# A change to a kernel

A Trainium2 kernel in Tile. Each change is traced through the code before it is run; then its result is given, and at the end why.

## The inputs

From the reference program:

~~~python
D_MODEL = 2048
BATCH = 1
SEQ = 256
DEPTH = 2
CONV_DIM = 512
CONV_K = 3
MLA_HEADS = 8
QK_NOPE = 128
QK_ROPE = 64
QK_HEAD = QK_NOPE + QK_ROPE
V_DIM = 128
MLA_DIM = MLA_HEADS * V_DIM
Q_LORA = 512
KV_LORA = 256
ROPE_THETA = 10000.0
Q_BLOCK = 128
RWKV_HEADS = 8
RWKV_N = 64
RWKV_DIM = RWKV_HEADS * RWKV_N
DECAY_LORA = 64
A_LORA = 64
RWKV_SHIFT_SIZES = (RWKV_DIM, DECAY_LORA, RWKV_DIM, RWKV_DIM, A_LORA)
RWKV_SHIFT_DIM = 3 * RWKV_DIM + DECAY_LORA + A_LORA
RWKV_GN_EPS = 64e-5
MIX_DIM = CONV_DIM + MLA_DIM + RWKV_DIM
IN_SIZES = (CONV_DIM, CONV_DIM, CONV_DIM, CONV_DIM,
            Q_LORA, KV_LORA, QK_ROPE, MLA_DIM,
            RWKV_SHIFT_DIM, RWKV_DIM)
IN_TOTAL = sum(IN_SIZES)
LN_EPS = 1e-5
RMS_EPS = 1e-6
DEEPNORM_ALPHA = (2 * DEPTH) ** 0.25
DEEPNORM_BETA = (8 * DEPTH) ** -0.25
kernel_name = "hybrid_conv_mla_rwkv7_deepnorm"
_drawn_inputs = setup_inputs
def setup_inputs(seed: int = 0) -> dict:
    key = jax.random.key(seed)
    ks = jax.random.split(key, 24)
    n = lambda i, shape: jax.random.normal(ks[i], shape, jnp.float32)
    L = DEPTH
    x = n(0, (BATCH, SEQ, D_MODEL))
    positions = (jnp.arange(SEQ, dtype=jnp.int32)[None, :]
                 + jax.random.randint(ks[1], (BATCH, 1), 0, 4096, dtype=jnp.int32))
    return {
        "x": x,
        "positions": positions,
        "w_in": n(2, (L, D_MODEL, IN_TOTAL)) * D_MODEL ** -0.5,
        "conv_w": n(3, (L, CONV_K, CONV_DIM)) * CONV_K ** -0.5,
        "q_norm_g": 1.0 + 0.02 * n(4, (L, Q_LORA)),
        "w_uq": n(5, (L, Q_LORA, MLA_HEADS * QK_HEAD)) * Q_LORA ** -0.5,
        "kv_norm_g": 1.0 + 0.02 * n(6, (L, KV_LORA)),
        "w_ukv": n(7, (L, KV_LORA, MLA_HEADS * (QK_NOPE + V_DIM))) * KV_LORA ** -0.5,
        "rwkv_mu": jax.random.uniform(ks[8], (L, RWKV_SHIFT_DIM), jnp.float32),
        "rwkv_w0": 0.3 * n(9, (L, RWKV_DIM)),
        "rwkv_w2": n(10, (L, DECAY_LORA, RWKV_DIM)) * 0.5 * DECAY_LORA ** -0.5,
        "rwkv_a0": 0.3 * n(11, (L, RWKV_DIM)),
        "rwkv_a2": n(12, (L, A_LORA, RWKV_DIM)) * 0.5 * A_LORA ** -0.5,
        "rwkv_k_k": 0.85 + 0.05 * n(13, (L, RWKV_DIM)),
        "rwkv_k_a": 1.0 + 0.05 * n(14, (L, RWKV_DIM)),
        "rwkv_r_k": 0.1 * n(15, (L, RWKV_HEADS, RWKV_N)),
        "rwkv_gn_g": 1.0 + 0.02 * n(16, (L, RWKV_DIM)),
        "rwkv_gn_b": 0.02 * n(17, (L, RWKV_DIM)),
        "w_out": n(18, (L, MIX_DIM, D_MODEL)) * MIX_DIM ** -0.5 * DEEPNORM_BETA,
        "ln_g": 1.0 + 0.02 * n(19, (L, D_MODEL)),
        "ln_b": 0.02 * n(20, (L, D_MODEL)),
    }
def setup_inputs(seed=0):
    import zlib
    import numpy as np
    out = dict(_drawn_inputs(seed))
    spreads = {}
    factors = {'q_norm_g': 8.0,
     'kv_norm_g': 8.0,
     'rwkv_w0': 3.236,
     'rwkv_w2': 5.567,
     'rwkv_k_k': 8.0,
     'rwkv_k_a': 6.001,
     'rwkv_gn_g': 8.0,
     'rwkv_gn_b': 8.0}
    for name, (base, spread) in spreads.items():
        noise = np.random.default_rng([zlib.crc32(name.encode()), seed]).standard_normal(out[name].shape)
        drawn = base * np.exp(spread * noise) if base else spread * noise
        out[name] = __import__('jax').numpy.asarray(drawn.astype(out[name].dtype))
    for name, factor in factors.items():
        out[name] = (out[name] * factor).astype(out[name].dtype)
    return out
~~~

## The kernel

This version passes the check below. Parts that the changes do not touch are left out, as marked.

~~~python
import math
from contextlib import ExitStack
import numpy as np
import concourse.bass as bass
import concourse.tile as tile
from concourse import mybir
from concourse._compat import with_exitstack
F32 = mybir.dt.float32
F32R = mybir.dt.float32r
I32 = mybir.dt.int32
AF = mybir.ActivationFunctionType
ALU = mybir.AluOpType
AX = mybir.AxisListType
P = 128
D = 2048
S = 256
L = 2
NKC = D // P
N4 = 6
NC4 = 5
AHEAD = 1500
N8 = 9
HEADS = 8
ALPHA = float((2 * L) ** 0.25)
SCALE = float(192.0 ** -0.5)
KAPPA = float(math.exp(-0.5))
LN_EPS = 1e-5
RMS_EPS = 1e-6
GN_EPS = 64e-5
C_CB, C_CC, C_CH, C_CG = 0, 512, 1024, 1536
C_CQ, C_CKV, C_KPE, C_MG = 2048, 2560, 2816, 2880
C_R = 3904
C_WD = C_R + 512
C_K = C_WD + 64
C_V = C_K + 512
C_AD = C_V + 512
C_RG = C_AD + 64
Q_CONV, Q_QG, Q_KVG, Q_MUR, Q_MUWA, Q_MUK, Q_MUV = 0, 12, 16, 18, 22, 23, 27
Q_W0, Q_A0, Q_KK, Q_KA, Q_RK, Q_GNG, Q_GNB, Q_LNG, Q_LNB = 31, 35, 39, 43, 47, 51, 55, 59, 75
NQ = 91
K_ID, K_BONE, K_ONE, K_GM, K_CM, K_IF, K_SG, K_W = 0, 128, 256, 384, 512, 896, 897, 898
GROUPS = ["k", "r", "a", "v", "cc", "ch", "cb", "cg", "cq", "rg", "mg0", "mg1"]
COLS = {
# ... lines 44 to 48 left out
def constants():
    c = np.zeros((P, K_W), np.float32)
    i = np.arange(P)
    c[:, K_ID:K_ID + P] = np.eye(P)
    c[:, K_BONE:K_BONE + P] = (i[:, None] // 64) == (i[None, :] // 64)
    c[:, K_ONE:K_ONE + P] = 1.0
    s, t = i[:, None] % 64, np.arange(64)[None, :]
    c[:, K_GM:K_GM + 64] = s < t
    c[:, K_GM + 64:K_GM + 128] = s <= t
    caus = np.where(i[None, :] <= i[:, None], 0.0, -1e30)
    c[:, K_CM:K_CM + 128] = caus
    c[:, K_CM + 256:K_CM + 384] = caus
# ... lines 61 to 63 left out
    e = np.broadcast_to(np.eye(32, dtype=np.float32).reshape(1, 1024), (64, 1024))
    return c, e
def lay_out(inp):
    inp = {k: np.asarray(v) for k, v in inp.items()}
    idx = np.concatenate([np.arange(c, c + w) for g in GROUPS for c, w in COLS[g]])
    w = inp["w_in"][:, :, idx].reshape(L, NKC, P, len(GROUPS), 512)
    o = {"x": inp["x"], "positions": inp["positions"]}
    o["xT"] = inp["x"][0].T.reshape(NKC, P, S).transpose(1, 0, 2)
    o["w_in"] = w.transpose(0, 3, 2, 1, 4)
    o["w_out"] = inp["w_out"].reshape(L, NKC, P, 4, 512).transpose(0, 3, 2, 1, 4)
    q = inp["w_uq"].reshape(L, 4, P, 4, 2, 192)
# ... lines 75 to 81 left out
    o["par"] = np.concatenate([r.reshape(L, -1, P) for r in rows], 1).transpose(2, 0, 1)
    o["wa"] = np.concatenate([inp["rwkv_w2"], inp["rwkv_a2"]], 1)
    o["gb"] = np.stack([inp["ln_g"], inp["ln_b"]], 1)
    o["cst"], o["eye32"] = constants()
    return {k: np.ascontiguousarray(v) for k, v in o.items()}
@with_exitstack
def hybrid_layers(ctx: ExitStack, tc: tile.TileContext, x, positions, xT, w_in, w_out, w_uq, w_ukv, par, wa_in, gb_in,
                  cst, eye32, out, taps=None, depth=L):
    nc = tc.nc
    taps = taps or {}
    PSUM = bass.MemoryType.PSUM
    cp = ctx.enter_context(tc.tile_pool(name="cp", bufs=1))
    pp = ctx.enter_context(tc.tile_pool(name="pp", bufs=4, space=PSUM))
    pm = ctx.enter_context(tc.tile_pool(name="pm", bufs=4, space=PSUM))
    wr = ctx.enter_context(tc.tile_pool(name="wr", bufs=3))
    wh = ctx.enter_context(tc.tile_pool(name="wh", bufs=4))
    sl = ctx.enter_context(tc.tile_pool(name="sl", bufs=1))
    sm = ctx.enter_context(tc.tile_pool(name="sm", bufs=2))
    dr = ctx.enter_context(tc.tile_pool(name="dr", bufs=1, space=bass.MemoryType.DRAM))
    V, A, G, T = nc.vector, nc.scalar, nc.gpsimd, nc.tensor
    def tap(name, ap):
        if name in taps:
            nc.sync.dma_start(taps[name], ap)
    def after(inst, earlier):
        tc.add_manual_dep(inst.ins, earlier.ins.name,
                          mybir.DependencyInfo(mybir.DependencyClass.NoSync, mybir.DependencyReason.DATA),
                          reason="loads no earlier than needed")
    cs = cp.tile([P, K_W], F32, tag="cs", name="cs")
    first_cs = nc.gpsimd.dma_start(cs, cst)
    ident = cs[:, K_ID:K_ID + P]
    bones = cs[:, K_BONE:K_BONE + P]
    ones = cs[:, K_ONE:K_ONE + P]
    gmask = cs[:, K_GM:K_GM + P]
    def slot(tag, name, shape=(P, 4, S), bufs=1, dt=F32):
        return sl.tile(list(shape), dt, tag=tag, name=name, bufs=bufs)
    def s4(name, shape=(P, 4, S)):
        return slot("s4", name, shape, N4)
    def c4(name, shape=(P, 4, S), dt=F32):
        return slot("c4", name, shape, NC4, dt)
    def s8(name, shape=(P, 8, S), dt=F32):
        return slot("s8", name, shape, N8, dt)
    def pair(name):
        return s8(name, (P, 2, 4, S), F32R)
    hl = lambda tiles, kc: (tiles[kc // 4][:, 0, kc % 4, :], tiles[kc // 4][:, 1, kc % 4, :])
    hl2 = lambda tiles, kc: (tiles[kc // 4][:, 0, kc % 4:kc % 4 + 2, :], tiles[kc // 4][:, 1, kc % 4:kc % 4 + 2, :])
    def split_in(hi, lo, src):
        A.copy(hi, src)
        V.tensor_tensor(lo, src, hi.bitcast(F32), ALU.subtract)
    xres = x
    xs = [pair(f"x0_{g}") for g in range(4)]
    def load_x(k0, n):
        xt = c4(f"xt0_{k0}", (P, n, S))
        nc.sync.dma_start(xt, xT[:, k0:k0 + n, :])
        with tc.high_priority():
            for j in range(0, n, 2):
                m = min(2, n)
                t, at = xs[(k0 + j) // 4], (k0 + j) % 4
                split_in(t[:, 0, at:at + m, :], t[:, 1, at:at + m, :], xt[:, j:j + m, :])
    pars = cp.tile([P, L, NQ], F32, tag="pars", name="pars")
    first_par = nc.gpsimd.dma_start(pars, par)
    def load_params(l):
        pq = pars[:, l, :]
        pc = cp.tile([P, 29], F32, tag=f"pc{l}", name=f"pc{l}")
        V.tensor_scalar(pc[:, 0:13], pq[:, Q_MUR:Q_MUR + 13], -1.0, 1.0, ALU.mult, ALU.add)
        V.tensor_scalar(pc[:, 13:21], pq[:, Q_W0:Q_W0 + 8], 0.5, None, ALU.mult)
        V.tensor_scalar(pc[:, 21:25], pq[:, Q_KA:Q_KA + 4], 0.5, None, ALU.mult)
        V.tensor_scalar(pc[:, 25:29], pq[:, Q_KA:Q_KA + 4], -0.5, 1.0, ALU.mult, ALU.add)
        col = lambda j: pq[:, j:j + 1] if j < NQ else pc[:, j - NQ:j - NQ + 1]
        return dict(col=col, om=NQ - Q_MUR, hw=NQ + 13, ha=NQ + 17, hk=NQ + 21, ok=NQ + 25)
    posi = sm.tile([P, S], I32, tag="rs", name="posi", bufs=2)
    first_pos = nc.gpsimd.dma_start(posi, positions[0:1, :].to_broadcast([P, S]))
    cosT = cp.tile([P, S], F32, tag="cosT", name="cosT")
    sinT = cp.tile([P, S], F32, tag="sinT", name="sinT")
    def rope_tables():
        ang = sm.tile([P, S], F32, tag="rt", name="ang")
        nn = sm.tile([P, S], F32, tag="rt", name="nn")
        V.tensor_copy(ang, posi)
        V.tensor_scalar(ang, ang, cs[:, K_IF:K_IF + 1], None, ALU.mult)
        magic = 12582912.0
        V.tensor_scalar(nn, ang, float(np.float32(1.0 / (2 * math.pi))), magic, ALU.mult, ALU.add)
        V.tensor_scalar(nn, nn, magic, None, ALU.subtract)
        c1 = 6.28125
        c2 = float(np.float32(np.round((2 * math.pi - c1) * 2 ** 20) / 2 ** 20))
        c3 = float(np.float32(2 * math.pi - c1 - c2))
        for c in (c1, c2, c3):
            V.scalar_tensor_tensor(ang, nn, -c, ang, ALU.mult, ALU.add)
        lim = 3.1415925
        V.tensor_scalar(ang, ang, lim, -lim, ALU.min, ALU.max)
        A.activation(sinT, ang, AF.Sin, scale=cs[:, K_SG:K_SG + 1])
        V.scalar_tensor_tensor(nn, ang, -1.0, ang, ALU.mult, ALU.min)
        V.tensor_scalar(nn, nn, math.pi / 2, None, ALU.add)
        A.activation(cosT, nn, AF.Sin)
    running, done = [], set()
    def run(gen):
        running.append(gen)
    def tick(n=1):
        for _ in range(n):
            for g in list(running):
                if next(g, "end") == "end":
                    running.remove(g)
    def until(name):
        while name not in done:
            yield
    def finish(name):
        while name not in done:
            assert running
            tick()
    def split_w(raw, name):
        nk, n = raw.shape[1:]
        k = 1024 // n if n == 256 else 2
        hi = wh.tile([P, k, 1024 // k], F32R, tag="hi", name=f"hi_{name}")
        lo = wh.tile([P, k, 1024 // k], F32R, tag="lo", name=f"lo_{name}")
        with tc.high_priority(AHEAD):
            A.copy(hi[:, 0:nk, 0:n], raw)
            V.tensor_tensor(lo[:, 0:nk, 0:n], raw, hi[:, 0:nk, 0:n].bitcast(F32), ALU.subtract)
        return hi, lo
    def rsqrt(dst, src, scale, ep, shape, name):
        v = sm.tile([P] + shape, F32, tag="nv", name=f"nv_{name}", bufs=1)
        w = sm.tile([P] + shape, F32, tag="rt", name=f"nw_{name}")
        V.tensor_scalar(v, src, scale, ep, ALU.mult, ALU.add)
        A.activation(dst, v, AF.Sqrt)
        V.reciprocal(dst, dst)
        V.tensor_tensor(w, dst, dst, ALU.mult)
        V.scalar_tensor_tensor(w, w, -0.5, v, ALU.mult, ALU.mult)
        V.scalar_tensor_tensor(dst, w, 1.5, dst, ALU.add, ALU.mult)
    def inv_root(dst, v, shape, name):
        w = sm.tile([P] + shape, F32, tag="nr", name=f"nr_{name}")
        V.tensor_scalar(dst.bitcast(I32), v.bitcast(I32), -0.5, float(0x5F3759DF), ALU.mult, ALU.add)
        for _ in range(3):
            V.tensor_tensor(w, dst, dst, ALU.mult)
            V.scalar_tensor_tensor(w, w, -0.5, v, ALU.mult, ALU.mult)
            V.scalar_tensor_tensor(dst, w, 1.5, dst, ALU.add, ALU.mult)
    def mm3(o, lh, ll, rh, rl, first, last):
        m = T.matmul(o, lh, rh, start=first, stop=False, skip_group_check=True)
        T.matmul(o, lh, rl, start=False, stop=False, skip_group_check=True)
        T.matmul(o, ll, rh, start=False, stop=last, skip_group_check=True)
        return m
    def weights(src, n, k0, nk, name):
        raw = wr.tile([P, 4, n] if n < 512 else [P, 4, 512], F32, tag="raw", name=f"w_{name}")
        nc.sync.dma_start(raw[:, 0:nk], src[:, k0:k0 + nk, :])
        d = 4 if n == 256 else 2
        return [(k0 + k, split_w(raw[:, k:min(k + d, nk)], f"{name}_{k}")) for k in range(0, nk, d)]
    def in_group(l, xs, name):
        ps = [pp.tile([P, 2, S], F32, tag="acc", name=f"u_{name}{l}_{i}") for i in range(2)]
        first = l == 0 and name == GROUPS[0]
        steps = [(0, 1), (1, 1), (2, 2)] + [(k, 4) for k in (4, 8, 12)] if first else [(k, 4) for k in (0, 4, 8, 12)]
        for k0, step in steps:
            if first:
                load_x(k0, step)
            for k2, (hi, lo) in weights(w_in[l, GROUPS.index(name)], 512, k0, step, f"{name}{l}_{k0}"):
                for kc in range(k2, min(k2 + 2, k0 + step)):
                    k = kc - k2
                    for b in range(4):
                        m = mm3(ps[b // 2][:, b % 2, :], hi[:, k, b * P:(b + 1) * P], lo[:, k, b * P:(b + 1) * P],
                            *hl(xs, kc), kc == 0 and b % 2 == 0, kc == NKC - 1)
                        if first and kc == 2 and b == 0:
                            for d in (first_cs, first_par, first_pos):
                                after(d, m)
                if not (first and k0 < 2):
                    tick()
        return [ps[0][:, 0, :], ps[0][:, 1, :], ps[1][:, 0, :], ps[1][:, 1, :]], ps
    def gate(ps2, name):
        th = sm.tile([P, 2, S], F32, tag="b2", name=f"th_{name}", bufs=3)
        with tc.high_priority(AHEAD):
            A.activation(th, ps2, AF.Tanh, scale=0.5)
        sg = sm.tile([P, 2, S], F32, tag="b2", name=f"sg_{name}", bufs=3)
        with tc.high_priority(AHEAD):
            V.scalar_tensor_tensor(sg, th, 1.0, ps2, ALU.add, ALU.mult)
        return sg
    UNITS = [(h, c) for c in range(4) for h in range(HEADS)]
    def shift_mix(pq, dst, u, mcol):
        col = pq["col"]
        with tc.high_priority(AHEAD):
            A.activation(dst, u, AF.Identity, scale=col(mcol + pq["om"]))
            V.scalar_tensor_tensor(dst[:, 1:S], u[:, 0:S - 1], col(mcol), dst[:, 1:S], ALU.mult, ALU.add)
    chunks = lambda a: a.rearrange("p (c t) -> p c t", t=64)
    halves = [slice(0, 64), slice(64, 128)]
    def rwkv(l, pq, u, t):
        yield from until(f"k{l}")
        yield from rwkv_k(l, pq, t, u["k"][0])
        yield from until(f"r{l}")
        yield from rwkv_r(l, pq, t, u["r"][0])
        yield from until(f"a{l}")
        yield from rwkv_decay(l, pq, t, u["a"][0][0])
        yield from rwkv_scale(l, pq, t)
        yield from rwkv_products(l, t)
        inv = rwkv_inverse(l, t)
        while f"v{l}" not in done:
            next(inv)
            yield
        yield from rwkv_v(l, pq, t, u["v"][0])
        fill = rwkv_pairs(l, t)
        while True:
            a, b = next(inv, "end"), next(fill, "end")
            if a == b == "end":
                break
            yield
        yield from rwkv_chain(l, t)
        done.add(f"chain{l}")
        yield from rwkv_norm(l, pq, t)
        yield from until(f"rg{l}")
        yield from rwkv_gate(l, t, u["rg"][1])
    def rwkv_k(l, pq, st, uk):
        col = pq["col"]
        kx, ksq, kkn, rn = s4(f"kx{l}"), s4(f"ksq{l}"), s4(f"kkn{l}"), s4(f"rn{l}")
        for b in range(4):
            shift_mix(pq, kx[:, b, :], uk[b], Q_MUK + b)
            if b % 2:
                yield
        for b in range(4):
            A.activation(kkn[:, b, :], kx[:, b, :], AF.Identity, scale=col(Q_KK + b))
            A.activation(ksq[:, b, :], kkn[:, b, :], AF.Square)
            if b % 2:
                yield
        for b2 in range(2):
            pn = pm.tile([P, 2, S], F32, tag="m", name=f"pn{l}_{b2}")
            T.matmul(pn, bones, ksq[:, 2 * b2:2 * b2 + 2, :], start=True, stop=True)
            V.tensor_scalar(rn[:, 2 * b2:2 * b2 + 2, :], pn, 1e-24, None, ALU.max)
        yield
        A.activation(rn, rn, AF.Sqrt)
        V.reciprocal(rn, rn)
        yield
        V.tensor_tensor(kkn, kkn, rn, ALU.mult)
        st.update(kx=kx, kkn=kkn)
    def rwkv_r(l, pq, st, ur):
        rx = s4(f"rx{l}")
        for b in range(4):
            shift_mix(pq, rx[:, b, :], ur[b], Q_MUR + b)
            if b % 2:
                yield
        st["rx"] = rx
    def rwkv_decay(l, pq, st, us):
        col = pq["col"]
        wa = sm.tile([P, 512], F32, tag="b2", name=f"wa{l}", bufs=3)
        nc.scalar.dma_start(wa, wa_in[l])
        wa_x = sm.tile([P, S], F32, tag="rs", name=f"wax{l}", bufs=2)
        shift_mix(pq, wa_x, us, Q_MUWA)
        A.activation(wa_x[0:64, :], wa_x[0:64, :], AF.Tanh)
        cuma = s8(f"cuma{l}", (P, 4, 4, 96))
        cumb = s8(f"cumb{l}", (P, 4, 4, 96))
        V.memset(cuma[:, :, :, 0:32], 0.0)
        V.memset(cumb[:, :, :, 0:32], 0.0)
        tha = s4(f"tha{l}")
        yield
        for b in range(4):
            pw = pm.tile([P, S], F32, tag="m", name=f"pw{l}_{b}")
            T.matmul(pw, wa[0:64, b * P:(b + 1) * P], wa_x[0:64, :], start=True, stop=True)
            A.activation(cuma[:, b, :, 32:96], pw.rearrange("p (c t) -> p c t", c=4), AF.Tanh,
                         scale=0.5, bias=col(pq["hw"] + b))
            pa = pm.tile([P, S], F32, tag="m", name=f"pa{l}_{b}")
            T.matmul(pa, wa[64:128, b * P:(b + 1) * P], wa_x[64:128, :], start=True, stop=True)
            A.activation(tha[:, b, :], pa, AF.Tanh, scale=0.5, bias=col(pq["ha"] + b))
            if b % 2:
                yield
        ca = cuma.rearrange("p b c t -> p (b c) t")
        cb = cumb.rearrange("p b c t -> p (b c) t")
        V.tensor_scalar(ca[:, :, 32:96], ca[:, :, 32:96], 0.5, 0.5, ALU.mult, ALU.add)
        for d in (1, 2, 4, 8, 16, 32):
            V.tensor_tensor(cb[:, :, 32:96], ca[:, :, 32:96], ca[:, :, 32 - d:96 - d], ALU.add)
            ca, cb = cb, ca
            yield
        pe = slot("pe", f"pe{l}", (P, 16, 65))
        V.memset(pe[:, :, 0:1], 1.0)
        A.activation(pe[:, :, 1:65], ca[:, :, 32:96], AF.Exp, scale=-KAPPA)
        pinv = s4(f"pinv{l}")
        A.activation(pinv.rearrange("p b (c t) -> p (b c) t", t=64), ca[:, :, 32:96], AF.Exp, scale=KAPPA)
        st.update(pe=pe, pinv=pinv, tha=tha)
        yield
    def rwkv_scale(l, pq, st):
        col = pq["col"]
        kx, kkn, rx, tha, pe, pinv = (st[k] for k in ("kx", "kkn", "rx", "tha", "pe", "pinv"))
        kp = s4(f"kp{l}")
        for b in range(4):
            A.activation(kp[:, b, :], tha[:, b, :], AF.Identity, scale=col(pq["hk"] + b), bias=col(pq["ok"] + b))
# ... lines 356 to 378 left out
    def rwkv_v(l, pq, st, uv):
        rx = st["rx"]
        vx = s4(f"vx{l}")
        for b in range(4):
            shift_mix(pq, vx[:, b, :], uv[b], Q_MUV + b)
            if b % 2:
                yield
        bon = s4(f"bon{l}")
        for b2 in range(2):
            pb = pm.tile([P, 2, S], F32, tag="m", name=f"pb{l}_{b2}")
            T.matmul(pb, bones, rx[:, 2 * b2:2 * b2 + 2, :], start=True, stop=True)
            V.tensor_tensor(bon[:, 2 * b2:2 * b2 + 2, :], pb, vx[:, 2 * b2:2 * b2 + 2, :], ALU.mult)
            yield
        st["bon"], st["vx"] = bon, vx
    def rwkv_products(l, st):
        ar, bk = st["ar"], st["bk"]
        gs = [s8(f"gs{l}_{i}", (P, 2, HEADS, P)) for i in range(2)]
        for c in range(4):
            cc = slice(c * 64, (c + 1) * 64)
            for par in range(2):
                r = halves[par]
                pg = pm.tile([P, 4, P], F32, tag="m", name=f"pg{l}_{c}_{par}")
                for b in range(4):
                    T.matmul(pg[:, b, :].rearrange("p (q t) -> p q t", q=2), bk[r, b * 4 + c, :], ar[r, b, :, cc],
                             start=True, stop=True)
                gv = gs[c // 2][:, c % 2].rearrange("p (b q) t -> p b q t", q=2)[:, :, par, :]
                st["mark"] = V.tensor_tensor(gv, pg, gmask.unsqueeze(1).to_broadcast([P, 4, P]), ALU.mult)
            yield
        st["gs"] = gs
        col, rx, kp = params[l]["col"], st["rx"], st["kp"]
        for b in range(4):
            V.scalar_tensor_tensor(rx[:, b, :], rx[:, b, :], col(Q_RK + b), kp[:, b, :], ALU.mult, ALU.mult)
    def rwkv_inverse(l, st):
        gs = st["gs"]
        bd = dr.tile([64, 32, 32], F32, tag=f"bd{l}", name=f"bd{l}")
        for par in range(2):
            for k in range(2):
                r = slice(par * 64 + k * 32, par * 64 + k * 32 + 32)
                u0 = (par * 2 + k) * 16
                for i in range(2):
                    src = gs[i].rearrange("p c (b q) t -> p c b q t", q=2)[r, :, :, par, k * 32:k * 32 + 32]
                    nc.sync.dma_start(bd[u0 + 8 * i:u0 + 8 * i + 8].rearrange("(c b) i j -> i c b j", b=4), src)
        bt = s4(f"bt{l}", (64, 32, 32))
        nc.sync.dma_start(bt, bd)
        xi = s4(f"xi{l}", (64, 32, 32))
        after(nc.sync.dma_start(xi, eye32.rearrange("p (i j) -> p i j", j=32)), st["mark"])
        yield
        yield
        yield
        n = 0
        for j in range(31, 0, -1):
            w = 32 - j
            tm = sm.tile([64, j, w], F32, tag="rt", name=f"tm{l}_{j}")
            V.tensor_tensor(tm, bt[:, 0:j, j:j + 1].to_broadcast([64, j, w]),
                            xi[:, j:j + 1, j:32].to_broadcast([64, j, w]), ALU.mult)
            V.tensor_tensor(xi[:, 0:j, j:32], xi[:, 0:j, j:32], tm, ALU.add)
            n += 1
# ... lines 436 to 438 left out
        xd = dr.tile([64, 32, 32], F32, tag=f"xd{l}", name=f"xd{l}")
        nc.sync.dma_start(xd, xi)
        xq = s4(f"xq{l}", (P, 4, 4, 64))
        xt1 = sm.tile([P, 4, 4, 32], F32, tag="s", name=f"xt1{l}")
        V.memset(xq, 0.0)
        yield
        for par in range(2):
            for k in range(2):
                r = slice(par * 64 + k * 32, par * 64 + k * 32 + 32)
                u0 = (par * 2 + k) * 16
                nc.sync.dma_start(xq[r, :, :, k * 32:k * 32 + 32],
                                    xd[u0:u0 + 16].rearrange("(c b) i j -> i c b j", b=4))
        yield
        yield
        for par in range(2):
# ... lines 454 to 456 left out
        zs = sm.tile([P, 16, 32], F32, tag="pts", name=f"zs{l}")
        for par in range(2):
            a0_, b0_ = par * 64, par * 64 + 32
            pz = pm.tile([P, 16, 32], F32, tag="m", name=f"pz{l}_{par}")
            for c in range(4):
                for b in range(4):
                    T.matmul(pz[b0_:b0_ + 32, c * 4 + b, :], gs[c // 2][a0_:a0_ + 32, c % 2, 2 * b + par, 32:64],
                             xt1[a0_:a0_ + 32, c, b, :], start=True, stop=True)
            V.tensor_copy(zs[b0_:b0_ + 32], pz[b0_:b0_ + 32])
        yield
        for par in range(2):
            a0_, b0_ = par * 64, par * 64 + 32
            px = pm.tile([P, 16, 32], F32, tag="m", name=f"px{l}_{par}")
            for c in range(4):
                for b in range(4):
                    T.matmul(px[a0_:a0_ + 32, c * 4 + b, :], zs[b0_:b0_ + 32, c * 4 + b, :],
                             xq[b0_:b0_ + 32, c, b, 32:64], start=True, stop=True)
            V.tensor_copy(xq[a0_:a0_ + 32, :, :, 32:64].rearrange("p c b t -> p (c b) t"), px[a0_:a0_ + 32])
        yield
        st["xq"] = xq
    def rwkv_pairs(l, st):
# ... lines 478 to 480 left out
        for b2 in range(2):
            for par in range(2):
                r = halves[par]
                pk = pm.tile([P, 2, 4, 64], F32, tag="m", name=f"pk{l}_{b2}_{par}")
                for bb in range(2):
                    for c in range(4):
                        T.transpose(pk[:, bb, c, :], bk[r, (b2 * 2 + bb) * 4 + c, :], ident[r, r])
                for bb in range(2):
                    A.copy(hv(bkt, slice(0, 128), b2 * 2 + bb, par), pk[:, bb])
            yield
        uvt = s8(f"uvt{l}", (P, 4, HEADS, 64))
        for b2 in range(2):
            for par in range(2):
                r, o = halves[par], halves[1 - par]
                pv = pm.tile([P, 2, 4, 64], F32, tag="m", name=f"pv{l}_{b2}_{par}")
                for bb in range(2):
                    for c in range(4):
                        T.matmul(pv[o, bb, c, :], vx[r, b2 * 2 + bb, c * 64:(c + 1) * 64], ident[r, r],
                                 start=True, stop=True)
                for bb in range(2):
# ... lines 501 to 504 left out
        for c2 in range(2):
            pq_ = pm.tile([P, 2, 4, 64], F32, tag="m", name=f"pq{l}_{c2}")
# ... lines 507 to 517 left out
    def rwkv_chain(l, st):
        gs, xq, uvt, bkt, qs, ar, pe = (st[k] for k in ("gs", "xq", "uvt", "bkt", "qs", "ar", "pe"))
        y = s4(f"y{l}", (P, 2, HEADS, 64))
        rs = halves
        state = None
        def out(c, state):
            cc = slice(c * 64, (c + 1) * 64)
            yr = halves[c % 2]
            for par in range(2):
                py = pm.tile([P, 4, 64], F32, tag="m", name=f"py{l}_{c}_{par}")
                for b in range(4):
                    h = 2 * b + par
                    T.matmul(py[yr, b, :], gs[c // 2][:, c % 2, h, 64:128], uvt[:, c, h, :], start=True, stop=state is None)
                    if state is not None:
                        T.matmul(py[yr, b, :], ar[rs[par], b, 1, cc], state[rs[par], b, :], start=False, stop=True)
                A.copy(y[:, c // 2].rearrange("p (b q) t -> p b q t", q=2)[yr, :, par, :], py[yr])
        for c in range(4):
# ... lines 535 to 537 left out
            else:
                pr_ = pm.tile([P, 4, 64], F32, tag="m", name=f"prh{l}_{c}")
# ... lines 540 to 545 left out
            pu = pm.tile([P, 4, 64], F32, tag="m", name=f"pu{l}_{c}")
# ... lines 547 to 556 left out
            if c < 3:
                pst = pm.tile([P, 4, 64], F32, tag="m", name=f"pst{l}_{c}")
# ... lines 559 to 576 left out
    def rwkv_norm(l, pq, st):
# ... lines 578 to 580 left out
        mean = sm.tile([P, 16], F32, tag="gm", name=f"gm{l}")
# ... lines 582 to 587 left out
        var = sm.tile([P, 16], F32, tag="gv", name=f"gv{l}")
        V.tensor_reduce(var, sq, AX.X, ALU.add)
        rs_ = sm.tile([P, 16], F32, tag="grs", name=f"grs{l}", bufs=1)
# ... lines 591 to 596 left out
        for b2 in range(2):
            pt = pm.tile([P, 2, S], F32, tag="m", name=f"pt{l}_{b2}")
# ... lines 599 to 610 left out
    def rwkv_gate(l, st, urg):
        yy = st["yy"]
        st["mr"] = pair(f"mr{l}")
        for b2 in range(2):
            bs = slice(b2 * 2, b2 * 2 + 2)
            sg = gate(urg[b2], f"rg{l}_{b2}")
            V.scalar_tensor_tensor(yy[:, bs, :], sg, 0.5, yy[:, bs, :], ALU.mult, ALU.mult)
            split_in(*hl2([st["mr"]], b2 * 2), yy[:, bs, :])
            yield
    def latent(l, pq, u, t):
        col = pq["col"]
        yield from until(f"a{l}")
        t["kpe"] = slot("kpe", f"kpe{l}", (P, S))
        with tc.high_priority(AHEAD):
            rope(t["kpe"], u["a"][0][1], f"k{l}")
        kv = squares(l, "kv", [u["a"][1][1]], 2)
        yield from until(f"cq{l}")
        q = squares(l, "q", u["cq"][1], 4)
        yield
        t["hl"] = yield from rms(l, "kv", *kv, 2, Q_KVG, col)
        t["hlq"] = yield from rms(l, "q", *q, 4, Q_QG, col)
        done.update((f"kvn{l}", f"qn{l}"))
        yield from until(f"uq{l}")
        yield from mla_attend(l, t)
        for half in range(2):
            yield from until(f"mg{half}{l}")
            yield from mla_gate(l, t, half, u[f"mg{half}"][1])
        done.add(f"ma{l}")
    def squares(l, name, us, nb):
        c = c4(f"c{name}{l}", (P, nb, S))
        sqs = []
        with tc.high_priority(AHEAD):
            for i, u in enumerate(us):
                sq = sm.tile([P, 2, S], F32, tag="b2", name=f"s{name}{l}_{i}", bufs=3)
# ... lines 645 to 649 left out
        rs_ = sm.tile([P, S], F32, tag="rs", name=f"sum{name}{l}", bufs=2)
        V.tensor_tensor(rs_, sqs[0][:, 0, :], sqs[0][:, 1, :], ALU.add)
        return c, rs_
    def rms(l, name, c, rs_, nb, gcol, col):
        pr_ = pm.tile([P, S], F32, tag="m", name=f"prs{name}{l}")
        T.matmul(pr_, ones, rs_, start=True, stop=True)
# ... lines 656 to 669 left out
    def rope(dst, ps, name):
        tmp = sm.tile([P, S], F32, tag="rt", name=f"rt_{name}")
        V.tensor_tensor(dst, ps, cosT, ALU.mult)
        for q in range(4):
            o = slice(q * 32, q * 32 + 32)
            i = slice((q ^ 1) * 32, (q ^ 1) * 32 + 32)
            V.tensor_tensor(tmp[o, :], ps[i, :], sinT[o, :], ALU.mult)
        V.tensor_tensor(dst, dst, tmp, ALU.add)
    def mla_kv(l, st):
        hi, lo = st["hl"]
        kn = s8(f"kn{l}", (P, HEADS, S))
        vt = s8(f"vt{l}", (P, 2, HEADS, P))
        for h2 in range(4):
            (_, (whi, wlo)), = weights(w_ukv[l, h2], 512, 0, 2, f"ukv{l}_{h2}")
            pk = pp.tile([P, 2, S], F32, tag="acc", name=f"pkn{l}_{h2}")
            pv = pp.tile([P, 2, S], F32, tag="acc", name=f"pvt{l}_{h2}")
# ... lines 686 to 700 left out
    def mla_q(l, st):
        hi, lo = st["hlq"]
        qn = s8(f"qn{l}", (P, HEADS, S))
        qp = c4(f"qp{l}")
        for g in range(4):
            raws = [hl_ for _, hl_ in weights(w_uq[l, g], 384, 0, 4, f"uq{l}_{g}")]
            pn = pp.tile([P, 2, S], F32, tag="acc", name=f"pqn{l}_{g}")
            pe_ = pp.tile([P, S], F32, tag="acc", name=f"pqp{l}_{g}")
# ... lines 709 to 720 left out
    def mla_attend(l, st):
# ... lines 722 to 724 left out
        def scores(h):
            r = halves[h % 2]
            ps = pm.tile([P, 384], F32, tag="m", name=f"sc{l}_{h}")
            for q0, k1, o in ((0, 128, slice(0, 128)), (128, 256, slice(128, 384))):
                T.matmul(ps[:, o], qn[:, h, q0:q0 + P], kn[:, h, 0:k1], start=True, stop=False)
                T.matmul(ps[:, o], qp[r, h // 2, q0:q0 + P], kpe[r, 0:k1], start=False, stop=True)
            s = sm.tile([P, 384], F32, tag="s", name=f"s{l}_{h}")
            mx = sm.tile([P, 6], F32, tag="mx", name=f"mx{l}_{h}")
            for i, o in both:
                V.tensor_tensor_reduce(s[:, o], ps[:, o], cs[:, K_CM + o.start:K_CM + o.stop], 1.0, -3.0e38,
                                       ALU.add, ALU.max, mx[:, i:i + 1])
            V.tensor_scalar(mx[:, 2:4], mx[:, 0:2], -SCALE, None, ALU.mult)
            for i, o in both:
                A.activation(s[:, o], s[:, o], AF.Exp, scale=SCALE, bias=mx[:, 2 + i:3 + i],
                             accum_out=mx[:, 4 + i:5 + i])
            V.reciprocal(mx[:, 4:6], mx[:, 4:6])
            for i, o in both:
                V.tensor_scalar(s[:, o], s[:, o], mx[:, 4 + i:5 + i], None, ALU.mult)
            live[h] = s
        def turn(h):
            s = live[h]
            pt = pm.tile([P, 3, P], F32, tag="m", name=f"ptr{l}_{h}")
            for i in range(3):
                T.transpose(pt[:, i, :], s[:, i * P:i * P + P], ident)
            pts = sm.tile([P, 3, P], F32, tag="pts", name=f"pts{l}_{h}")
            A.copy(pts, pt)
            live[h] = pts
        def values(h):
            pts = live.pop(h)
            po = pm.tile([P, S], F32, tag="m", name=f"po{l}_{h}")
            T.matmul(po[:, P:S], vt[:, 1, h, :], pts[:, 2, :], start=True, stop=False, skip_group_check=True)
            T.matmul(po, vt[:, 0, h, :], pts[:, 0:2, :], start=False, stop=True, skip_group_check=True)
            A.copy(qn[:, h, :], po)
        for h in range(HEADS + 3):
# ... lines 759 to 766 left out
    def mla_gate(l, st, half, umg):
        ot = st["ot"]
        m = st[f"ma{half}"] = pair(f"ma{l}_{half}")
        for i in range(2):
            sg = gate(umg[i], f"mg{l}_{half}_{i}")
            h0 = half * 4 + i * 2
            y = ot[:, h0:h0 + 2, :]
            st["mark"] = V.scalar_tensor_tensor(y, sg, 0.5, y, ALU.mult, ALU.mult)
            split_in(*hl2([m], i * 2), y)
            yield
    def conv(l, pq, u, t):
        col = pq["col"]
        yield from until(f"cc{l}")
        x = c4(f"cu{l}")
        with tc.high_priority(AHEAD):
            for i in range(2):
                A.copy(x[:, 2 * i:2 * i + 2, :], u["cc"][1][i])
        yield from until(f"ch{l}")
        with tc.high_priority(AHEAD):
            for i in range(2):
                V.tensor_tensor(x[:, 2 * i:2 * i + 2, :], u["ch"][1][i], x[:, 2 * i:2 * i + 2, :], ALU.mult)
        yield
        y = c4(f"cy{l}")
        for b in range(4):
            A.activation(y[:, b, :], x[:, b, :], AF.Identity, scale=col(Q_CONV + 8 + b))
            for d in (1, 2):
                V.scalar_tensor_tensor(y[:, b, d:S], x[:, b, 0:S - d], col(Q_CONV + 8 - 4 * d + b), y[:, b, d:S],
                                       ALU.mult, ALU.add)
            if b % 2:
                yield
        yield from until(f"cb{l}")
        with tc.high_priority(AHEAD):
            for i in range(2):
                V.tensor_tensor(y[:, 2 * i:2 * i + 2, :], u["cb"][1][i], y[:, 2 * i:2 * i + 2, :], ALU.mult)
        yield from until(f"cg{l}")
        for i in range(2):
            sg = gate(u["cg"][1][i], f"cg{l}_{i}")
            v = y[:, 2 * i:2 * i + 2, :]
            V.scalar_tensor_tensor(v, sg, 0.5, v, ALU.mult, ALU.mult)
            yield
        yield from until(f"chain{l}")
        m = t["mc"] = pair(f"mc{l}")
        for i in range(2):
            split_in(*hl2([m], 2 * i), y[:, 2 * i:2 * i + 2, :])
            yield
    def out_proj(l, ms, xres, last, mark):
        zs, gbs = [], []
        stats = sm.tile([P, 2, 5, 6], F32, tag="bst", name=f"bst{l}")
        mv = sm.tile([P, 2, 2], F32, tag="mv", name=f"mv{l}")
        rstd = sm.tile([P, 2], F32, tag="rstd", name=f"rstd{l}")
        xs = None if last else [pair(f"x{l + 1}_{g}") for g in range(4)]
        xn = out if last else dr.tile([1, S, D], F32, tag=f"x{l}", name=f"xres{l}")
        col = params[l]["col"]
        def add(po, g, at, n, h, i):
            z = zs[g][:, h, at:at + n]
            V.scalar_tensor_tensor(z, z, ALPHA, po, ALU.mult, ALU.add)
            V.bn_stats(stats[:, h, i, :], z)
        def rows(g):
            return xn[0, :, g * 512:(g + 1) * 512].rearrange("(h p) c -> p h c", p=P)
        def norm(h):
            with tc.high_priority(2 * AHEAD):
                V.bn_aggr(mv[:, h, :], stats[:, h].rearrange("p g s -> p (g s)"))
                V.tensor_scalar(mv[:, h, 1:2], mv[:, h, 1:2], LN_EPS, None, ALU.add)
                inv_root(rstd[:, h:h + 1], mv[:, h, 1:2], [1], f"ln{l}_{h}")
                for g in range(4):
                    z = zs[g][:, h, :]
                    if last:
                        V.scalar_tensor_tensor(z, z, mv[:, h, 0:1], gbs[g][:, 0, :], ALU.subtract, ALU.mult)
                        V.scalar_tensor_tensor(z, z, rstd[:, h:h + 1], gbs[g][:, 1, :], ALU.mult, ALU.add)
                        (nc.sync if g % 2 else nc.scalar).dma_start(rows(g)[:, h], z)
                        continue
                    V.tensor_scalar(z, z, mv[:, h, 0:1], rstd[:, h:h + 1], ALU.subtract, ALU.mult)
                    for j0, nj in ([(0, 2), (2, 2)] if g == 0 else [(0, 4)]):
                        pt = pm.tile([P, nj, P], F32, tag="m", name=f"xt{l}_{h}_{g}_{j0}")
                        xf = sm.tile([P, nj, P], F32, tag="b2", name=f"xf{l}_{h}_{g}_{j0}", bufs=3)
                        for j in range(nj):
                            T.transpose(pt[:, j, :], z[:, (j0 + j) * P:(j0 + j + 1) * P], ident)
                        for j in range(nj):
                            kc = g * 4 + j0 + j
                            A.activation(xf[:, j, :], pt[:, j, :], AF.Identity, scale=col(Q_LNG + kc), bias=col(Q_LNB + kc))
                        hi, lo = (xs[g][:, i, j0:j0 + nj, h * P:(h + 1) * P] for i in range(2))
                        V.tensor_copy(hi, xf)
                        V.tensor_tensor(lo, xf, hi.bitcast(F32), ALU.subtract)
        order = [0, 12, 4, 8]
        for g in range(4):
            xr = c4(f"xr{l}_{g}", (P, 2, 512))
            after(nc.scalar.dma_start(xr, xres[0, :, g * 512:(g + 1) * 512].rearrange("(h p) c -> p h c", p=P)), mark)
            zs.append(xr)
            gb = s4(f"gb{l}_{g}", (P, 2, 512))
            after(nc.scalar.dma_start(gb, gb_in[l:l + 1, :, g * 512:(g + 1) * 512].to_broadcast([P, 2, 512])), mark)
            gbs.append(gb)
            for at, n in ([(0, 512)] if g < 3 else [(0, 256), (256, 256)]):
                split = at > 0
                po = [pp.tile([P, n], F32, tag="acc", name=f"po{l}_{g}_{at}_{h}") for h in range(2)]
                ws = []
                for k0 in order:
                    ws += weights(w_out[l, g][:, :, at:at + n], n, k0, 4, f"wo{l}_{g}_{at}_{k0}")
                    if split:
                        continue
                    for k2, (whi, wlo) in ws:
                        for kc in range(k2, k2 + whi.shape[1]):
                            mh, ml = hl(ms, kc)
                            for h in range(2):
                                t = slice(h * P, h * P + P)
                                mm3(po[h], mh[:, t], ml[:, t], whi[:, kc - k2, 0:n], wlo[:, kc - k2, 0:n],
                                    kc == order[0], kc == order[-1] + 3)
                    ws = []
                for h in range(2):
                    if split:
                        t = slice(h * P, h * P + P)
                        for k2, (whi, wlo) in ws:
                            for kc in range(k2, k2 + whi.shape[1]):
                                mh, ml = hl(ms, kc)
                                mm3(po[h], mh[:, t], ml[:, t], whi[:, kc - k2, 0:n], wlo[:, kc - k2, 0:n],
                                    kc == order[0], kc == order[-1] + 3)
                    add(po[h], g, at, n, h, g + (at > 0))
                    if split:
                        norm(h)
        if not last:
            for g in range(4):
                for h in range(2):
                    G.tensor_tensor(zs[g][:, h, :], zs[g][:, h, :], gbs[g][:, 0, :], ALU.mult)
                    G.tensor_tensor(zs[g][:, h, :], zs[g][:, h, :], gbs[g][:, 1, :], ALU.add)
                nc.gpsimd.dma_start(rows(g), zs[g])
        return xn, xs
    if taps.get("free"):
        print("free SBUF", tile.free_sbuf_bytes_per_partition(tc))
    params = []
    for l in range(depth):
        u, t = {}, {}
        def grp(name):
            u[name] = in_group(l, xs, name)
            done.add(f"{name}{l}")
            tick()
        if l == 0:
            pars_loaded = True
        params.append(load_params(l))
        run(rwkv(l, params[l], u, t))
        run(latent(l, params[l], u, t))
        run(conv(l, params[l], u, t))
        for name in ("k", "r", "a", "v", "cq", "cc", "ch", "cb", "cg"):
            grp(name)
            if l == 0 and name == "k":
                rope_tables()
        finish(f"kvn{l}")
        mla_kv(l, t)
        finish(f"qn{l}")
        mla_q(l, t)
        done.add(f"uq{l}")
        for name in ("rg", "mg0", "mg1"):
            grp(name)
        finish(f"ma{l}")
        xres, xs = out_proj(l, [t["mc"], t["ma0"], t["ma1"], t["mr"]], xres, l == depth - 1, t["mark"])
_INS = ["x", "positions", "xT", "w_in", "w_out", "w_uq", "w_ukv", "par", "wa", "gb", "cst", "eye32"]
def kernel(**inputs):
    import concourse.bacc as bacc
    from concourse.bass_utils import run_bass_kernel_spmd
    nc = bacc.Bacc("TRN2", target_bir_lowering=False, num_devices=1)
    arrays, args = {}, []
    laid = lay_out(inputs)
    for name in _INS:
        a = laid[name]
        arrays[f"in_{name}_dram"] = a
        args.append(nc.dram_tensor(f"in_{name}_dram", a.shape, mybir.dt.from_np(a.dtype), kind="ExternalInput").ap())
    args.append(nc.dram_tensor("out_0_dram", (1, S, D), F32, kind="ExternalOutput").ap())
    with tile.TileContext(nc, schedule_with_timeline_sim=True) as tc:
        hybrid_layers(tc, *args)
    r = run_bass_kernel_spmd(nc, [arrays], core_ids=[0])
    return r.results[0]["out_0_dram"]
~~~

## The check

Each version is built for the chip and then run in the instruction-level simulator with its race detector on. The run must end, and the outputs must be finite and agree with the reference within bounds. A version can fail by a data race, a semaphore race, a deadlock, NaN or inf, wrong values, a read of memory that it has not written, or a refusal by the build. The simulator fills memory that was never written with NaN and refuses most reads of bytes that still belong to an earlier tile. Tile gives a tile its slot at its first write; tiles of one tag take their slots in the order in which the code first writes them, while other ready work may be reordered; a deadlock over slots is found when the kernel is built.

## Change 1, to the kernel above

~~~diff
--- before.py
+++ after.py
@@ -19,6 +19,7 @@
 N4 = 6
 NC4 = 5
 AHEAD = 1500
+WARM = 8
 N8 = 9
 HEADS = 8
 ALPHA = float((2 * L) ** 0.25)
@@ -107,15 +108,21 @@
                           mybir.DependencyInfo(mybir.DependencyClass.NoSync, mybir.DependencyReason.DATA),
                           reason="loads no earlier than needed")
     cs = cp.tile([P, K_W], F32, tag="cs", name="cs")
-    first_cs = nc.gpsimd.dma_start(cs, cst)
     ident = cs[:, K_ID:K_ID + P]
     bones = cs[:, K_BONE:K_BONE + P]
     ones = cs[:, K_ONE:K_ONE + P]
     gmask = cs[:, K_GM:K_GM + P]
+    pars = cp.tile([P, L, NQ], F32, tag="pars", name="pars")
+    posi = sm.tile([P, S], I32, tag="rs", name="posi", bufs=2)
+    def load_constants(x):
+        G.tensor_copy(pars[0:1, 0, 0:1], x[0:1, 0:1])
+        nc.gpsimd.dma_start(pars, par)
+        nc.gpsimd.dma_start(cs, cst)
+        nc.gpsimd.dma_start(posi, positions[0:1, :].to_broadcast([P, S]))
     def slot(tag, name, shape=(P, 4, S), bufs=1, dt=F32):
         return sl.tile(list(shape), dt, tag=tag, name=name, bufs=bufs)
-    def s4(name, shape=(P, 4, S)):
-        return slot("s4", name, shape, N4)
+    def s4(name, shape=(P, 4, S), dt=F32):
+        return slot("s4", name, shape, N4, dt)
     def c4(name, shape=(P, 4, S), dt=F32):
         return slot("c4", name, shape, NC4, dt)
     def s8(name, shape=(P, 8, S), dt=F32):
@@ -129,16 +136,25 @@
         V.tensor_tensor(lo, src, hi.bitcast(F32), ALU.subtract)
     xres = x
     xs = [pair(f"x0_{g}") for g in range(4)]
+    STEPS = [(0, 1), (1, 1), (2, 2), (4, 2), (6, 2), (8, 4), (12, 4)]
     def load_x(k0, n):
         xt = c4(f"xt0_{k0}", (P, n, S))
-        nc.sync.dma_start(xt, xT[:, k0:k0 + n, :])
+        (nc.gpsimd if k0 else nc.sync).dma_start(xt, xT[:, k0:k0 + n, :])
         with tc.high_priority():
             for j in range(0, n, 2):
                 m = min(2, n)
                 t, at = xs[(k0 + j) // 4], (k0 + j) % 4
                 split_in(t[:, 0, at:at + m, :], t[:, 1, at:at + m, :], xt[:, j:j + m, :])
-    pars = cp.tile([P, L, NQ], F32, tag="pars", name="pars")
-    first_par = nc.gpsimd.dma_start(pars, par)
+        if k0 == 8:
+            load_constants(xt[:, 0, :])
+    def warm_up():
+        z = s4("zero", (P, 512))
+        V.memset(z, 0.0)
+        zr = s4("zeror", (P, 512), F32R)
+        V.tensor_copy(zr, z)
+        pz = pm.tile([P, 512], F32, tag="m", name="pzero")
+        for i in range(WARM):
+            T.matmul(pz, zr[:, 0:P], zr, start=True, stop=True)
     def load_params(l):
         pq = pars[:, l, :]
         pc = cp.tile([P, 29], F32, tag=f"pc{l}", name=f"pc{l}")
@@ -148,8 +164,6 @@
         V.tensor_scalar(pc[:, 25:29], pq[:, Q_KA:Q_KA + 4], -0.5, 1.0, ALU.mult, ALU.add)
         col = lambda j: pq[:, j:j + 1] if j < NQ else pc[:, j - NQ:j - NQ + 1]
         return dict(col=col, om=NQ - Q_MUR, hw=NQ + 13, ha=NQ + 17, hk=NQ + 21, ok=NQ + 25)
-    posi = sm.tile([P, S], I32, tag="rs", name="posi", bufs=2)
-    first_pos = nc.gpsimd.dma_start(posi, positions[0:1, :].to_broadcast([P, S]))
     cosT = cp.tile([P, S], F32, tag="cosT", name="cosT")
     sinT = cp.tile([P, S], F32, tag="sinT", name="sinT")
     def rope_tables():
@@ -199,8 +213,7 @@
         v = sm.tile([P] + shape, F32, tag="nv", name=f"nv_{name}", bufs=1)
         w = sm.tile([P] + shape, F32, tag="rt", name=f"nw_{name}")
         V.tensor_scalar(v, src, scale, ep, ALU.mult, ALU.add)
-        A.activation(dst, v, AF.Sqrt)
-        V.reciprocal(dst, dst)
+        A.activation(dst, v, AF.Abs_reciprocal_sqrt)
         V.tensor_tensor(w, dst, dst, ALU.mult)
         V.scalar_tensor_tensor(w, w, -0.5, v, ALU.mult, ALU.mult)
         V.scalar_tensor_tensor(dst, w, 1.5, dst, ALU.add, ALU.mult)
@@ -212,31 +225,31 @@
             V.scalar_tensor_tensor(w, w, -0.5, v, ALU.mult, ALU.mult)
             V.scalar_tensor_tensor(dst, w, 1.5, dst, ALU.add, ALU.mult)
     def mm3(o, lh, ll, rh, rl, first, last):
-        m = T.matmul(o, lh, rh, start=first, stop=False, skip_group_check=True)
+        T.matmul(o, lh, rh, start=first, stop=False, skip_group_check=True)
         T.matmul(o, lh, rl, start=False, stop=False, skip_group_check=True)
         T.matmul(o, ll, rh, start=False, stop=last, skip_group_check=True)
-        return m
-    def weights(src, n, k0, nk, name):
-        raw = wr.tile([P, 4, n] if n < 512 else [P, 4, 512], F32, tag="raw", name=f"w_{name}")
+    def weights(src, n, k0, nk, name, raw=None):
+        if raw is None:
+            raw = wr.tile([P, 4, n] if n < 512 else [P, 4, 512], F32, tag="raw", name=f"w_{name}")
         nc.sync.dma_start(raw[:, 0:nk], src[:, k0:k0 + nk, :])
         d = 4 if n == 256 else 2
         return [(k0 + k, split_w(raw[:, k:min(k + d, nk)], f"{name}_{k}")) for k in range(0, nk, d)]
     def in_group(l, xs, name):
         ps = [pp.tile([P, 2, S], F32, tag="acc", name=f"u_{name}{l}_{i}") for i in range(2)]
         first = l == 0 and name == GROUPS[0]
-        steps = [(0, 1), (1, 1), (2, 2)] + [(k, 4) for k in (4, 8, 12)] if first else [(k, 4) for k in (0, 4, 8, 12)]
-        for k0, step in steps:
+        if first:
+            warm_up()
+        for k0, step in STEPS if first else [(k, 4) for k in (0, 4, 8, 12)]:
+            raw = None
             if first:
                 load_x(k0, step)
-            for k2, (hi, lo) in weights(w_in[l, GROUPS.index(name)], 512, k0, step, f"{name}{l}_{k0}"):
+                raw = s4(f"w_first{k0}", (P, step, 512)) if step < 4 else None
+            for k2, (hi, lo) in weights(w_in[l, GROUPS.index(name)], 512, k0, step, f"{name}{l}_{k0}", raw):
                 for kc in range(k2, min(k2 + 2, k0 + step)):
                     k = kc - k2
                     for b in range(4):
-                        m = mm3(ps[b // 2][:, b % 2, :], hi[:, k, b * P:(b + 1) * P], lo[:, k, b * P:(b + 1) * P],
+                        mm3(ps[b // 2][:, b % 2, :], hi[:, k, b * P:(b + 1) * P], lo[:, k, b * P:(b + 1) * P],
                             *hl(xs, kc), kc == 0 and b % 2 == 0, kc == NKC - 1)
-                        if first and kc == 2 and b == 0:
-                            for d in (first_cs, first_par, first_pos):
-                                after(d, m)
                 if not (first and k0 < 2):
                     tick()
         return [ps[0][:, 0, :], ps[0][:, 1, :], ps[1][:, 0, :], ps[1][:, 1, :]], ps
@@ -296,11 +309,13 @@
         for b2 in range(2):
             pn = pm.tile([P, 2, S], F32, tag="m", name=f"pn{l}_{b2}")
             T.matmul(pn, bones, ksq[:, 2 * b2:2 * b2 + 2, :], start=True, stop=True)
-            V.tensor_scalar(rn[:, 2 * b2:2 * b2 + 2, :], pn, 1e-24, None, ALU.max)
-        yield
-        A.activation(rn, rn, AF.Sqrt)
-        V.reciprocal(rn, rn)
-        yield
+            V.tensor_scalar(ksq[:, 2 * b2:2 * b2 + 2, :], pn, 1e-24, None, ALU.max)
+        yield
+        A.activation(rn, ksq, AF.Abs_reciprocal_sqrt)
+        V.tensor_tensor(ksq, ksq, rn, ALU.mult)
+        V.scalar_tensor_tensor(ksq, ksq, -0.5, rn, ALU.mult, ALU.mult)
+        yield
+        V.scalar_tensor_tensor(rn, ksq, 1.5, rn, ALU.add, ALU.mult)
         V.tensor_tensor(kkn, kkn, rn, ALU.mult)
         st.update(kx=kx, kkn=kkn)
     def rwkv_r(l, pq, st, ur):
@@ -313,7 +328,7 @@
     def rwkv_decay(l, pq, st, us):
         col = pq["col"]
         wa = sm.tile([P, 512], F32, tag="b2", name=f"wa{l}", bufs=3)
-        nc.scalar.dma_start(wa, wa_in[l])
+        nc.gpsimd.dma_start(wa, wa_in[l])
         wa_x = sm.tile([P, S], F32, tag="rs", name=f"wax{l}", bufs=2)
         shift_mix(pq, wa_x, us, Q_MUWA)
         A.activation(wa_x[0:64, :], wa_x[0:64, :], AF.Tanh)
@@ -898,14 +913,14 @@
             u[name] = in_group(l, xs, name)
             done.add(f"{name}{l}")
             tick()
-        if l == 0:
-            pars_loaded = True
-        params.append(load_params(l))
-        run(rwkv(l, params[l], u, t))
-        run(latent(l, params[l], u, t))
-        run(conv(l, params[l], u, t))
         for name in ("k", "r", "a", "v", "cq", "cc", "ch", "cb", "cg"):
             grp(name)
+            if name == "k":
+                params.append(load_params(l))
+                run(rwkv(l, params[l], u, t))
+                run(latent(l, params[l], u, t))
+                run(conv(l, params[l], u, t))
+                tick()
             if l == 0 and name == "k":
                 rope_tables()
         finish(f"kvn{l}")
~~~

### Trace

1. The hunks in order.
- `WARM = 8` is added.
- The `cs`, `par` and `posi` loads move into `load_constants`, which first does `G.tensor_copy(pars[0:1, 0, 0:1], x[0:1, 0:1])`. `s4` gains a dtype.
- `STEPS` has seven entries. `load_x` issues from gpsimd when `k0` is nonzero and calls `load_constants` at `k0 == 8`.
- `warm_up` uses two `s4` tiles and one `pm` tile, with eight matmuls.
- `rsqrt` replaces Sqrt plus reciprocal by `Abs_reciprocal_sqrt`.
- `mm3` returns nothing, and `weights` takes an optional `raw`. `in_group` uses `STEPS`, with `s4` tiles as raw buffers for steps below 4. The three `after` edges go.
- `rwkv_k` keeps the clamped sum in `ksq` and adds a Newton step into `rn`.
- The `wa` load moves from scalar to gpsimd.
- `load_params` and the three `run` calls move to after `grp("k")`, with an extra `tick()`.

2. `load_constants`: who writes `pars`, `cs` and `posi` before their first reads? It is called in trip `k0 = 8` of the first group. `G.tensor_copy` writes one element of `pars` from `xt0_8`, which `dma_start(xt, xT[:, 8:12, :])` has filled. `dma_start(pars, par)` then overwrites the whole [128, 2, 91] tile. This is a write after write on one tile, which Tile orders by semaphore. The first reader of `pars` is `load_params(0)`, now traced after `grp("k")`. The first reader of `cs` is `rope_tables` or `rwkv_k` with `bones`, also after that group. `posi` is read in `rope_tables`. Had `load_params` stayed in front of the group it would have read unwritten bytes; its move to the `if name == "k"` block closes this.

3. Operands of that copy: source and destination are both [1, 1] F32 in SBUF at partition 0. GpSimd may read and write SBUF, and no PSUM is involved, so it is legal.

4. The c4 ring: `NC4 = 5`, and the first group takes seven tiles, `xt0_0, 1, 2, 4, 6, 8, 12`. `xt0_8` reuses the slot of `xt0_0` and `xt0_12` that of `xt0_1`. Those are released once `split_in` on ScalarE and VectorE has read them. Can gpsimd block itself? Its queue holds xt 1, 2, 4, 6, 8, the copy, three constant loads and xt 12. The load of `xt0_8` waits for the splits of `xt0_0`, which arrives on the sync queue, and those splits wait on no gpsimd work. The copy waits on `xt0_8`, which is earlier on the same queue. `xt0_12` waits on the splits of `xt0_1`, also earlier. There is no cycle. The DMAs read different HBM ranges and have no dtype cast.

5. The loop over `STEPS`: `(0,1)` covers kc 0, `(1,1)` covers 1, `(2,2)` covers 2 and 3, `(4,2)` covers 4 and 5, `(6,2)` covers 6 and 7, `(8,4)` covers 8 to 11, and `(12,4)` covers 12 to 15. All sixteen appear once.
- For `k0 = 6`, `load_x` has `j = 0`, t = `xs[1]`, at = 2, writing blocks 2:4 of xs[1]. `hl(xs, 6)` reads `xs[1]` block 2, so the index matches.
- For `k0 = 1`, m is 1 in `m = min(2, n)`, t = `xs[0]`, at = 1, and the source slice `xt[:, 0:2]` of a one-block tile clips to one block, as in the old trip with the same step.
- For `k0 = 8`, j is 0 and 2, blocks 0:2 and 2:4 of xs[2].

6. `weights` with `raw` passed: `raw` is [128, step, 512]. For step 2, `raw[:, 0:2]` receives `src[:, 4:6, :]`, `d = 2`, one `split_w` with nk = 2 into hi [128, 2, 512]. For step 1, nk = 1 and `hi[:, 0:1, 0:512]` is written. The matmul loop then reads `k = 0` only, since the bound is `min(k2 + 2, k0 + step)`. For step 4, `raw` is None and a `wr` tile is made. No unwritten half of `hi` is read.

7. The s4 ring: `N4 = 6`. First writes are zero, zeror, w_first0, 1, 2, 4, then w_first6, which needs zero's slot. That slot is free after `V.tensor_copy(zr, z)`. `kx0`, ksq, kkn and rn take slots from among zeror's, free after the eight warm-up matmuls, and the w_first slots freed by the splits. The largest new tile is 2*512*4 = 4096 bytes, equal to the existing (P, 4, 256) F32 slot, so the pool does not grow.

8. `warm_up`: `zr` is F32R and written by `tensor_copy`, a rounding producer like the hi tiles. Stationary is [128, 128], moving [128, 512], and the output 512 fp32 is one 2 KiB bank, the limit in the Trainium skill's PSUM page. Each has `start=True`, so every write clears and overwrites. `pzero` has its own `pm` slot of four; beside the four `pp` banks this is eight. Nothing reads `pzero`; its release follows the matmuls, and the next `m` tile can take the bank. The groups in `acc` lie in other banks, so their written bits are not cleared.

9. Accumulation in the first group: `start` is true at `kc == 0 and b % 2 == 0`, once per bank. Block b = 1 finds its columns' bits cleared and overwrites. This is unchanged by the new steps, and `kc == 15` still carries the stop.

10. Arithmetic in `rwkv_k`: with v = max(pn, 1e-24) in `ksq` and r the approximate root, the lines give v*r, then (v*r)*(-0.5)*r = -0.5*v*r^2, then (that + 1.5)*r. This is one Newton step for v^(-1/2). At v = 1e-24, r is 1e12 and v*r is 1e-12, so there is no overflow. Does writing `ksq` harm the second matmul? b2 = 0 writes blocks 0:2 after its own matmul has read them, and b2 = 1 reads blocks 2:4. Disjoint, and the same-block pair is a tracked write after read. `rn` is fully written by the activation before any read.

11. `rsqrt`: `dst` is written by the activation, `v` keeps its value, and the same Newton lines follow. `v` is a mean square plus a positive epsilon where its printed form shows. Is the function itself usable? The Trainium skill warns of `Rsqrt` and `Reciprocal`; it does not say anything about `Abs_reciprocal_sqrt`. A Newton step squares any small relative error, so values stay near fp32. The caller's lines in `rms` are left out. Dropping Sqrt while adding one function cannot plainly exceed the eight-set limit.

12. Generators: before, the three were parked on `until` through the k group, then one tick ran `rwkv_k` to its first yield. Now `grp`'s tick finds none of them, and the new `tick()` after `run` does the same advance; latent stops at `until(a)` and conv at `until(cc)`. The tick count from there on is equal. `params.append` precedes `run`, so `params[l]` in `rwkv_products` exists. `done` holds `k0` by then.

13. The `wa` load on gpsimd: it writes a `b2` slot, which Tile makes wait for the former reader. Those readers are on VectorE and TensorE. In layer 1 the earlier gpsimd work includes the `G.tensor_tensor` pair and the `rows(g)` stores of layer 0, none of which needs `wa1`. The matmul on `wa` waits on its semaphore. No cycle appears.

14. Removed edges: `after(d, m)` was a NoSync edge for load timing, not protection; data order for `cs`, `pars` and `posi` comes from the tracked accesses. `posi` is still the first `rs` tile written, before `wax0`. `m` has no reader left in the printed lines.

15. Weighing: no access lacks a writer or an ordering. The riskiest new access is the one-element copy into `pars` followed by its full DMA, closed by tile tracking and by `load_params` moving after the first group. The remaining doubt is whether the builder and simulator take `Abs_reciprocal_sqrt` with adequate accuracy. The forecast is that the version will pass.

Verdict before the run: it passes the check (chance of passing: 85 in 100).

### Result

The version passed the check.

## Why change 1 passed

A near version read memory that it had not written, or went out of bounds:

~~~text
RuntimeError: Attempt to read data for sbuf tensor pars_79 (id: 7) accessed memory that's uninitialized
~~~

From that version to this one:

~~~diff
--- before.py
+++ after.py
@@ -914,12 +914,12 @@
             done.add(f"{name}{l}")
             tick()
-        if l == 0:
-            pars_loaded = True
-        params.append(load_params(l))
-        run(rwkv(l, params[l], u, t))
-        run(latent(l, params[l], u, t))
-        run(conv(l, params[l], u, t))
         for name in ("k", "r", "a", "v", "cq", "cc", "ch", "cb", "cg"):
             grp(name)
+            if name == "k":
+                params.append(load_params(l))
+                run(rwkv(l, params[l], u, t))
+                run(latent(l, params[l], u, t))
+                run(conv(l, params[l], u, t))
+                tick()
             if l == 0 and name == "k":
                 rope_tables()
~~~

Dependencies and written bytes follow the order in which the code issues instructions. The change puts `nc.gpsimd.dma_start(pars, par)` inside `load_constants`, which `load_x` calls only at `k0 == 8`, in the middle of the first group. Every reader of `pars` must therefore be issued after that load.

The lines that keep this right are `if name == "k":` with `params.append(load_params(l))` placed after `grp(name)`. The first reads, such as `pq[:, Q_MUR:Q_MUR + 13]`, then have the load as their traced producer. The generators start there too, and the added `tick()` gives `rwkv_k` its first advance, as the old tick inside `grp` did.

The near version differs only there. It calls `load_params(l)` before the group loop, while the load is still issued at `k0 == 8`. Its run stopped with "sbuf tensor pars_79 ... uninitialized". The message names the tensor but not the instruction; the reader is most likely the first `V.tensor_scalar` of `load_params`.

In the kernel before the change, the same early call was safe because `first_par = nc.gpsimd.dma_start(pars, par)` was issued ahead of it. The deciding rule comes from the code's order and the message.

The trace in hindsight. The forecast was right. Step 2 decided it: it found the load at `k0 = 8` and said that `load_params` in front of the group "would have read unwritten bytes", which is the near version's failure.

One detail of step 5 is false: for `k0 = 1`, m is 1, so the source slice `xt[:, j:j + m, :]` is `xt[:, 0:1, :]` and nothing is clipped. The forecast did not rest on it. 

The recounts hold: seven `xt0` tiles on five `c4` slots, `w_first6` as the seventh `s4` tile on six slots, 4096 bytes at most, and kc 0 to 15 each once.

The result settles the doubt of steps 11 and 15: build and simulator accept `Abs_reciprocal_sqrt` within the bounds. Its accuracy on a chip is not run. Step 11 also rested on the left-out part of `rms`, and its remark on the set limit was a guess.

To carry over. When a change moves a constant's load into a later helper or loop trip, find the trip that issues the load and check that every function reading the tile is called after it in the code.
